# A change to a kernel

A Trainium2 kernel in Tile for eight cores. Each change is traced through the code before it is run; then its result is given, and at the end why.

## The reference

~~~python
import jax, jax.numpy as jnp
from jax import lax
import numpy as np
D_MODEL = 4096
BATCH = 1
SEQ = 256
DEPTH = 1
D_MIX = D_MODEL
W_LRU = D_MIX // 2
W_ATT = D_MIX - W_LRU
LRU_BLOCKS = 16
LRU_BW = W_LRU // LRU_BLOCKS
CONV_W = 4
C_RG = 8.0
N_HEADS = 16
HEAD_DIM = W_ATT // N_HEADS
GRID_W = 64
WIN_R = 8
WIN_C = 16
EPS = 1e-6
D_IN = 2 * W_LRU + 4 * W_ATT
kernel_name = "hybrid_rglru_natten_parallel_heads"
def rms_norm(x, g):
    x32 = x.astype(jnp.float32)
    y = x32 * lax.rsqrt(jnp.mean(x32 * x32, axis=-1, keepdims=True) + EPS)
    return (y * g.astype(jnp.float32)).astype(x.dtype)
def _lin_combine(left, right):
    a_l, b_l = left
    a_r, b_r = right
    return a_l * a_r, a_r * b_l + b_r
def rglru_bidir(xa, conv_w, conv_b, wa, ba, wx, bx, lam):
    B, S, W = xa.shape
    xp = jnp.pad(xa, ((0, 0), (CONV_W // 2, CONV_W - 1 - CONV_W // 2), (0, 0)))
    xc = sum(xp[:, j:j + S] * conv_w[j] for j in range(CONV_W)) + conv_b
    xb = xc.reshape(B, S, LRU_BLOCKS, LRU_BW)
    r = jax.nn.sigmoid((jnp.einsum('bsnk,enkj->ebsnj', xb, wa).reshape(2, B, S, W)
                        + ba[:, None, None]).astype(jnp.float32))
    i = jax.nn.sigmoid((jnp.einsum('bsnk,enkj->ebsnj', xb, wx).reshape(2, B, S, W)
                        + bx[:, None, None]).astype(jnp.float32))
    log_a = -C_RG * r * jax.nn.softplus(-lam.astype(jnp.float32))[:, None, None]
    a = jnp.exp(log_a)
    b = jnp.sqrt(-jnp.expm1(2.0 * log_a)) * (i * xc.astype(jnp.float32)[None])
    _, h_f = lax.associative_scan(_lin_combine, (a[0], b[0]), axis=1)
    _, h_b = lax.associative_scan(_lin_combine, (a[1], b[1]), axis=1, reverse=True)
    return (h_f + h_b).astype(xa.dtype)
def neighbourhood_attention(q, k, v, rpb):
    B, S, H, Dh = q.shape
    rows = S // GRID_W
    kr = min(WIN_R, rows)
    kc = WIN_C
    scale = Dh ** -0.5
    qg = q.reshape(B, rows, GRID_W, H, Dh)
    kg = k.reshape(B, rows, GRID_W, H, Dh)
    vg = v.reshape(B, rows, GRID_W, H, Dh)
    col = jnp.arange(GRID_W)
    c_start = jnp.clip(col - kc // 2, 0, GRID_W - kc)
    col_idx = c_start[:, None] + jnp.arange(kc)
    col_off = col_idx - col[:, None] + (WIN_C - 1)
    def row_block(args):
        r, q_row = args
        r_start = jnp.clip(r - kr // 2, 0, rows - kr)
        row_idx = r_start + jnp.arange(kr)
        ridx = row_idx[:, None, None]
        cidx = col_idx[None]
        kb = kg[:, ridx, cidx]
        vb = vg[:, ridx, cidx]
        row_off = row_idx - r + (WIN_R - 1)
        bias = rpb[:, row_off[:, None, None], col_off[None]]
        bias = jnp.transpose(bias, (0, 2, 1, 3)).astype(jnp.float32)
        s = jnp.einsum('bchd,bkcwhd->bhckw', q_row, kb).astype(jnp.float32) * scale + bias
        p = jax.nn.softmax(s.reshape(B, H, GRID_W, kr * kc), axis=-1)
        p = p.reshape(B, H, GRID_W, kr, kc).astype(v.dtype)
        return jnp.einsum('bhckw,bkcwhd->bchd', p, vb)
    out = lax.map(row_block, (jnp.arange(rows), jnp.moveaxis(qg, 1, 0)))
    return jnp.moveaxis(out, 0, 1).reshape(B, S, H * Dh)
def hybrid_layer(x, cond, norm_g, w_ada, b_ada, w_in, conv_w, conv_b, lru_wa, lru_ba,
                 lru_wx, lru_bx, lru_lambda, rpb, gn_lru, gn_att, w_out):
    B, S, D = x.shape
    mod = cond @ w_ada + b_ada
    shift, scl, gate = jnp.split(mod, 3, axis=-1)
    h = rms_norm(x, norm_g) * (1.0 + scl[:, None]) + shift[:, None]
    p = h @ w_in
    cuts = [W_LRU, 2 * W_LRU, 2 * W_LRU + W_ATT, 2 * W_LRU + 2 * W_ATT, 2 * W_LRU + 3 * W_ATT]
    xa, ga, q, k, v, gb = jnp.split(p, cuts, axis=-1)
    ya = rglru_bidir(xa, conv_w, conv_b, lru_wa, lru_ba, lru_wx, lru_bx, lru_lambda)
    ya = rms_norm(ya, gn_lru) * jax.nn.silu(ga)
    yb = neighbourhood_attention(q.reshape(B, S, N_HEADS, HEAD_DIM),
                                 k.reshape(B, S, N_HEADS, HEAD_DIM),
                                 v.reshape(B, S, N_HEADS, HEAD_DIM), rpb)
    yb = rms_norm(yb, gn_att) * jax.nn.silu(gb)
    y = jnp.concatenate([ya, yb], axis=-1) @ w_out
    return x + gate[:, None] * y
def setup_float32(seed: int = 0) -> dict:
    key = jax.random.key(0)
    ks = jax.random.split(key, 20)
    nrm = jax.random.normal
    f32 = jnp.float32
    u = jax.random.uniform(ks[12], (DEPTH, 2, W_LRU), f32, 0.9, 0.999)
    a0 = u ** (1.0 / C_RG)
    return {
        "x": nrm(ks[0], (BATCH, SEQ, D_MODEL), f32),
        "c": nrm(ks[1], (BATCH, D_MODEL), f32),
        "norm_g": 1.0 + 0.01 * nrm(ks[2], (DEPTH, D_MODEL), f32),
        "w_ada": nrm(ks[3], (DEPTH, D_MODEL, 3 * D_MODEL), f32) * (0.5 * D_MODEL ** -0.5),
        "b_ada": 0.01 * nrm(ks[4], (DEPTH, 3 * D_MODEL), f32),
        "w_in": nrm(ks[5], (DEPTH, D_MODEL, D_IN), f32) * D_MODEL ** -0.5,
        "conv_w": nrm(ks[6], (DEPTH, CONV_W, W_LRU), f32) * CONV_W ** -0.5,
        "conv_b": 0.01 * nrm(ks[7], (DEPTH, W_LRU), f32),
        "lru_wa": nrm(ks[8], (DEPTH, 2, LRU_BLOCKS, LRU_BW, LRU_BW), f32) * LRU_BW ** -0.5,
        "lru_ba": 0.01 * nrm(ks[9], (DEPTH, 2, W_LRU), f32),
        "lru_wx": nrm(ks[10], (DEPTH, 2, LRU_BLOCKS, LRU_BW, LRU_BW), f32) * LRU_BW ** -0.5,
        "lru_bx": 0.01 * nrm(ks[11], (DEPTH, 2, W_LRU), f32),
        "lru_lambda": jnp.log(a0) - jnp.log1p(-a0),
        "rpb": 0.1 * nrm(ks[13], (DEPTH, N_HEADS, 2 * WIN_R - 1, 2 * WIN_C - 1), f32),
        "gn_lru": 1.0 + 0.01 * nrm(ks[14], (DEPTH, W_LRU), f32),
        "gn_att": 1.0 + 0.01 * nrm(ks[15], (DEPTH, W_ATT), f32),
        "w_out": nrm(ks[16], (DEPTH, D_MIX, D_MODEL), f32) * D_MIX ** -0.5,
        "final_g": 1.0 + 0.01 * nrm(ks[17], (D_MODEL,), f32),
    }
def reference_float32(x, c, norm_g, w_ada, b_ada, w_in, conv_w, conv_b, lru_wa, lru_ba, lru_wx,
              lru_bx, lru_lambda, rpb, gn_lru, gn_att, w_out, final_g):
    cond = jax.nn.silu(c)
    for l in range(DEPTH):
        x = hybrid_layer(x, cond, norm_g[l], w_ada[l], b_ada[l], w_in[l], conv_w[l], conv_b[l],
                         lru_wa[l], lru_ba[l], lru_wx[l], lru_bx[l], lru_lambda[l], rpb[l],
                         gn_lru[l], gn_att[l], w_out[l])
    return rms_norm(x, final_g)
_drawn_inputs = setup_float32
def setup_float32(seed=0):
    import zlib
    import numpy as np
    out = dict(_drawn_inputs(seed))
    spreads = {}
    factors = {'norm_g': 8.0,
     'b_ada': 6.088,
     'conv_b': 8.0,
     'lru_wa': 3.927,
     'lru_ba': 64.0,
     'lru_bx': 64.0,
     'rpb': 7.263,
     'gn_lru': 62.898,
     'gn_att': 62.475,
     'final_g': 31.851}
    for name, (base, spread) in spreads.items():
        noise = np.random.default_rng([zlib.crc32(name.encode()), seed]).standard_normal(out[name].shape)
        drawn = base * np.exp(spread * noise) if base else spread * noise
        out[name] = __import__('jax').numpy.asarray(drawn.astype(out[name].dtype))
    for name, factor in factors.items():
        out[name] = (out[name] * factor).astype(out[name].dtype)
    return out
def setup_inputs():
    return {k: jnp.asarray(v).astype(jnp.bfloat16) for k, v in setup_float32(0).items()}
def reference(**inputs):
    out = reference_float32(**{k: v.astype(jnp.float32) for k, v in inputs.items()})
    return jax.tree.map(lambda v: v.astype(jnp.bfloat16), out)
~~~

## The kernel

This version passes the check below.

~~~python
import contextlib
import numpy as np
import ml_dtypes
import concourse.tile as tile
import concourse.bass as bass
from concourse import mybir
from concourse.replica_groups import get_dma_mask_from_physical, logical_to_physical_core_id
BF = mybir.dt.bfloat16
F32 = mybir.dt.float32
AF = mybir.ActivationFunctionType
ALU = mybir.AluOpType
AX = mybir.AxisListType
CORES = ("core_a", "core_b", "hbm")
GROUPS = [list(range(8))]
NEG = -1e30
EPS = 1e-6
def input_shard_spec():
    return {
        "conv_w": (None, None, CORES),
        "conv_b": (None, CORES),
        "lru_wa": (None, None, CORES, None, None),
        "lru_ba": (None, None, CORES),
        "lru_wx": (None, None, CORES, None, None),
        "lru_bx": (None, None, CORES),
        "lru_lambda": (None, None, CORES),
        "rpb": (None, CORES, None, None),
        "gn_lru": (None, CORES),
        "gn_att": (None, CORES),
        "w_out": (None, None, CORES),
        "final_g": (CORES,),
    }
def _tables():
    ident = np.eye(128, dtype=np.float32)
    mask = np.zeros((128, 64), np.float32)
    for p in range(128):
        c = 63 - p % 64
        s = min(max(c - 8, 0), 48)
        row = np.full(64, NEG, np.float32)
        row[s:s + 16] = 0.0
        mask[p] = row
    return np.concatenate([ident, mask], axis=1).astype(ml_dtypes.bfloat16)
def kernel(tc, ins, outs):
    nc = tc.nc
    st = contextlib.ExitStack()
    with st:
        sb = st.enter_context(tc.sbuf_pool(name="sb", bufs=1))
        wp = st.enter_context(tc.sbuf_pool(name="wp", bufs=10))
        ps = st.enter_context(tc.psum_pool(name="ps", bufs=1))
        dr = st.enter_context(tc.tile_pool(name="dr", bufs=1, space=bass.MemoryType.DRAM))
        st.enter_context(tc.manual_schedule())
        _body(tc, nc, ins, outs, sb, wp, ps, dr)
def _body(tc, nc, ins, outs, sb, wp, ps, dr):
    x = ins["x"][0]
    w_in = ins["w_in"][0].rearrange("(k p) c -> p k c", p=128)
    w_ada = ins["w_ada"][0].rearrange("(d p) c -> p d c", p=128)
    w_out = ins["w_out"][0].rearrange("(k p) c -> p k c", p=128)
    out = outs[0][0]
    SYNC = mybir.DependencyInfo(mybir.DependencyClass.Sync, mybir.DependencyReason.DATA)
    table = nc.inline_tensor(_tables(), name="const_table")
    COL0 = {"xa": 0, "ga": 2048, "q": 4096, "k": 6144, "v": 8192, "gb": 10240}
    SECS = ("xa", "q", "k", "v", "ga", "gb")
    big = []
    def load(out_ap, in_ap, kib):
        d = nc.sync.dma_start(out=out_ap, in_=in_ap)
        ahead = 0
        for prev, size in reversed(big):
            ahead += size
            if ahead >= 1000:
                tc.add_manual_dep(d.ins, prev.ins.name, SYNC, reason="throttle")
                break
        big.append((d, kib))
        return d
    def wtile(name):
        return wp.tile([128, 4112], BF, name=name, tag="w")[:, 0:4096]
    xt = [sb.tile([128, 4112], BF, name=f"xt{t}", tag="b8", bufs=3) for t in range(2)]
    stA = sb.tile([128, 128], BF, name="stA")
    stB = sb.tile([64, 128], BF, name="stB")
    tabs = sb.tile([128, 192], BF, name="tabs")
    load(xt[0][:, 0:2048], x[0:128, 0:2048], 0)
    load(xt[0][:, 2048:4096], x[0:128, 2048:4096], 0)
    nc.scalar.dma_start(out=tabs[:], in_=table[:, :])
    nc.scalar.dma_start(out=stA[96:128, :], in_=ins["c"][0].rearrange("(r q) -> r q", q=128))
    nc.scalar.dma_start(out=stA[64:96, :], in_=ins["norm_g"][0].rearrange("(r q) -> r q", q=128))
    nc.scalar.dma_start(out=stA[0:64, :], in_=ins["b_ada"][0, 0:8192].rearrange("(r q) -> r q", q=128))
    load(xt[1][:, 0:2048], x[128:256, 0:2048], 256)
    load(xt[1][:, 2048:4096], x[128:256, 2048:4096], 256)
    pid = nc.sync.partition_id()
    pid_a = nc.scalar.partition_id()
    pid_g = nc.gpsimd.partition_id()
    wa_t, win_t = {}, {}
    def load_ada(c):
        for s in (1, 0):
            w = wtile("wa").rearrange("p (d e) -> p d e", d=4)
            for d in range(4):
                load(w[:, d:d + 1], w_ada[:, bass.ds(pid * 4 + d, 1), s * 4096 + c * 1024:s * 4096 + (c + 1) * 1024], 256)
            wa_t[c, s] = w
    def load_quarter(c, names):
        w = wtile("wq").rearrange("p (s k e) -> p s k e", s=2, k=8)
        for i, s in enumerate(names):
            for k in range(0, 8, 4):
                load(w[:, i, k:k + 4], w_in[:, c * 8 + k:c * 8 + k + 4, bass.ds(pid * 256 + COL0[s], 256)], 256)
            for k in range(8):
                win_t[s, c * 8 + k] = w[:, i, k, :]
    halves = {}
    def load_half(s, ks=range(0, 16, 4)):
        if s not in halves:
            halves[s] = wtile("wh").rearrange("p (k e) -> p k e", k=16)
        w = halves[s]
        for k in ks:
            load(w[:, k:k + 4], w_in[:, 16 + k:20 + k, bass.ds(pid * 256 + COL0[s], 256)], 256)
        for k in range(16):
            win_t[s, 16 + k] = w[:, k, :]
    nc.vector.memset(stB[:], 0.0)
    ones = sb.tile([128, 128], BF, name="ones")
    nc.vector.memset(ones[:], 1.0)
    half = sb.tile([128, 2], F32, name="half")
    junk = sb.tile([128, 1], F32, name="junk")
    nc.vector.memset(half[:], -0.5)
    epsc = sb.tile([128, 1], F32, name="epsc")
    nc.vector.memset(epsc[:], EPS)
    rp = sb.tile([14, 128], BF, name="rp")
    nc.vector.memset(rp[:], 0.0)
    xpad = sb.tile([128, 2, 259], F32, name="xpad")
    nc.vector.memset(xpad[:], 0.0)
    rows = {}
    pos = [0]
    def srow(name, ap, n, eng=nc.gpsimd):
        rows[name] = pos[0]
        eng.dma_start(out=stB[pos[0]:pos[0] + n, :], in_=ap)
        pos[0] += n
    srow("bgt", ins["b_ada"][0, bass.ds(pid_g * 512 + 8192, 512)].rearrange("(r q) -> r q", q=128), 4)
    srow("fg", ins["final_g"][:].rearrange("(r q) -> r q", q=128), 4)
    srow("cw", ins["conv_w"][0].rearrange("t (n q) -> (t n) q", q=128), 8)
    srow("cb", ins["conv_b"][0].rearrange("(n q) -> n q", q=128), 2)
    srow("ba", ins["lru_ba"][0].rearrange("e (n q) -> (e n) q", q=128), 4)
    srow("bx", ins["lru_bx"][0].rearrange("e (n q) -> (e n) q", q=128), 4)
    srow("lam", ins["lru_lambda"][0].rearrange("e (n q) -> (e n) q", q=128), 4)
    ident = tabs[:, 0:128]
    maskneg = tabs[0:64, 128:192]
    flip = sb.tile([64, 192], BF, name="flip")
    nc.vector.memset(flip[:], 0.0)
    nc.vector.tensor_copy(flip[:, 64:128], tabs[0:64, 63::-1])
    load_ada(0)
    load_quarter(0, ("xa", "q"))
    nc.sync.dma_start(out=rp[0:7, 48:79], in_=ins["rpb"][0, 0, 4:11, :])
    nc.sync.dma_start(out=rp[7:14, 48:79], in_=ins["rpb"][0, 1, 4:11, :])
    load_ada(1)
    rpd = dr.tile([14, 128], BF, name="rpd")
    nc.sync.dma_start(out=rpd[:], in_=rp[:])
    srow("gl", ins["gn_lru"][0].rearrange("(n q) -> n q", q=128), 2, nc.sync)
    srow("ga", ins["gn_att"][0].rearrange("(n q) -> n q", q=128), 2, nc.sync)
    load_quarter(0, ("k", "v"))
    load_quarter(0, ("ga", "gb"))
    lw = {}
    hm = [sb.tile([64, 7, 64], BF, name=f"hm{h}") for h in range(2)]
    rpa = rpd[:]
    def bank(tag, shape, name, dtype=F32):
        return ps.tile(shape, dtype, name=name, tag=tag, bufs=1)
    xT = sb.tile([128, 32, 256], F32, name="xT", tag="t32")
    hT = sb.tile([128, 32, 256], BF, name="hT")
    hflat = hT[:].rearrange("p k t -> p (k t)")
    ssx = sb.tile([128, 2, 2], F32, name="ssx")
    rsx = sb.tile([128, 2], F32, name="rsx")
    dgx = sb.tile([128, 2, 2, 128], BF, name="dgx")
    xres = sb.tile([128, 2, 512], BF, name="xres")
    def xstat(t):
        nc.scalar.activation(hflat[:, t * 4096:t * 4096 + 2048], xt[t][:, 0:2048], AF.Square, accum_out=ssx[:, t, 0:1])
        nc.vector.scalar_tensor_tensor(hflat[:, t * 4096 + 2048:(t + 1) * 4096], xt[t][:, 2048:4096], 1.0, xt[t][:, 2048:4096], ALU.mult, ALU.mult, accum_out=ssx[:, t, 1:2])
        r1 = rsx[:, t:t + 1]
        nc.vector.tensor_add(r1, ssx[:, t, 0:1], ssx[:, t, 1:2])
        nc.vector.tensor_scalar(r1, r1, 1.0 / 4096, EPS, ALU.mult, ALU.add)
        nc.gpsimd.tensor_tensor(r1, r1, half[:, 0:1], ALU.pow)
    def xdiag(t):
        r1 = rsx[:, t:t + 1]
        nc.vector.tensor_scalar(dgx[:, t, 0, :], ident, r1, None, ALU.mult)
        nc.vector.scalar_tensor_tensor(dgx[:, t, 1, :], ident, r1, dgx[:, t, 0, :], ALU.mult, ALU.subtract)
    xstat(0)
    xdiag(0)
    xstat(1)
    def keep_warm(n):
        wup = bank("tp", [128, 128], "wup")
        for i in range(n):
            nc.tensor.matmul(wup[:], lhsT=ones[:], rhs=ones[:], start=True, stop=True)
    keep_warm(64)
    colA = bank("gv", [128, 128], "colA", BF)
    nc.tensor.transpose(colA[:], stA[:], ident)
    condb = sb.tile([128, 32], BF, name="condb")
    nc.scalar.activation(condb[:], colA[:, 96:128], AF.Silu)
    condm = sb.tile([128, 4], BF, name="condm")
    nc.scalar.copy(condm[:], condb[:, bass.ds(pid_a * 4, 4)])
    gcol = sb.tile([128, 32], F32, name="gcol")
    nc.vector.tensor_copy(gcol[:], colA[:, 64:96])
    bmod = sb.tile([128, 4, 16], F32, name="bmod")
    nc.vector.tensor_scalar(bmod[:, :, 0:8], colA[:, 32:64].rearrange("p (c k) -> p c k", c=4), 1.0, 0.125, ALU.add, ALU.mult)
    nc.vector.tensor_scalar(bmod[:, :, 8:16], colA[:, 0:32].rearrange("p (c k) -> p c k", c=4), 0.125, None, ALU.mult)
    def xtrans(t, g):
        tp = bank("a_" + SECS[g % 6], [128, 4, 128], "tpx")
        for i in range(4):
            xs = xt[t][:, (g * 4 + i) * 128:(g * 4 + i + 1) * 128]
            nc.tensor.matmul(tp[:, i, :], lhsT=xs, rhs=dgx[:, t, 0, :], start=True, stop=False)
            nc.tensor.matmul(tp[:, i, :], lhsT=xs, rhs=dgx[:, t, 1, :], start=False, stop=True)
        if g % 2 == 0:
            nc.scalar.copy(xT[:, g * 4:(g + 1) * 4, t * 128:(t + 1) * 128], tp[:])
        else:
            nc.vector.tensor_copy(xT[:, g * 4:(g + 1) * 4, t * 128:(t + 1) * 128], tp[:])
    def gemv(gv, c, s):
        for d in range(4):
            for j in range(8):
                o = (1 - s) * 8 + j
                nc.tensor.matmul(gv[:, o:o + 1], lhsT=wa_t[c, s][:, d, j * 128:(j + 1) * 128], rhs=condm[:, d:d + 1],
                                 start=(s == 1 and d == 0 and j == 0), stop=(s == 0 and d == 3 and j == 7), skip_group_check=True)
    incs = {}
    mas = [sb.tile([128, 8, 16], F32, name=f"ma{c}") for c in range(4)]
    mst = contextlib.ExitStack()
    mcc = mst.enter_context(tc.collective(replica_groups=GROUPS, shared_outs=[m[:] for m in mas], sems=4))
    def mod_send(c, gv):
        part = sb.tile([128, 16], F32, name=f"part{c}")
        nc.vector.tensor_add(part[:], gv[:], bmod[:, c, :])
        incs[c] = mcc.remote_dma_broadcast_einops(mas[c][:], part[:], remote_sem=mcc.sems[c], repeat="R p f -> S p R f")
    def modulate(c):
        red = sb.tile([128, 16], F32, name=f"red{c}")
        mcc.wait_inc(mcc.sems[c], incs[c], acquire=[mas[c][:]])
        nc.vector.tensor_reduce(red[:], mas[c][:].rearrange("p r f -> p f r"), AX.X, ALU.add)
        nc.vector.tensor_mul(red[:, 0:8], red[:, 0:8], gcol[:, c * 8:(c + 1) * 8])
        for j in range(8):
            kt = c * 8 + j
            if j % 3 == 2 or j == 7:
                nc.scalar.activation(hT[:, kt, :], xT[:, kt, :], AF.Identity, scale=red[:, j:j + 1], bias=red[:, 8 + j:9 + j])
            else:
                nc.vector.tensor_scalar(hT[:, kt, :], xT[:, kt, :], red[:, j:j + 1], red[:, 8 + j:9 + j], ALU.mult, ALU.add)
    for g in range(4):
        xtrans(0, g)
    xdiag(1)
    for g in range(4, 8):
        xtrans(0, g)
    gv = bank("gv", [128, 16], "gv")
    for g in range(2):
        xtrans(1, g)
    gemv(gv, 0, 1)
    xtrans(1, 2)
    gemv(gv, 0, 0)
    mod_send(0, gv)
    for g in range(3, 8):
        xtrans(1, g)
    for t in range(2):
        nc.scalar.copy(xres[:, t, :], xt[t][:, bass.ds(pid_a * 512, 512)])
    accs = {}
    def section(s, ks):
        if s not in accs:
            accs[s] = bank("a_" + s, [128, 2, 256], "acc_" + s)
        for kt in ks:
            for i in range(2):
                wt = win_t[s, kt]
                a = accs[s][:, i, :]
                fl = dict(start=(kt == 0 and i == 0), stop=(kt == 31), skip_group_check=True)
                if s == "v":
                    nc.tensor.matmul(a, lhsT=hT[:, kt, i * 128:(i + 1) * 128], rhs=wt, **fl)
                else:
                    nc.tensor.matmul(a, lhsT=wt[:, i * 128:(i + 1) * 128], rhs=hT[:, kt, :], **fl)
    load_quarter(1, ("xa", "q"))
    load_ada(2)
    load_quarter(1, ("k", "v"))
    load_half("xa", (0, 4))
    load_ada(3)
    load_quarter(1, ("ga", "gb"))
    load_half("xa", (8, 12))
    for nm in ("lru_wa", "lru_wx"):
        w = sb.tile([128, 4, 128], BF, name=nm)
        load(w[:], ins[nm][0].rearrange("e n k j -> k (e n) j"), 240)
        lw[nm] = w
    def load_bias(h):
        hsrc = bass.AP(tensor=rpa.tensor, offset=rpa.offset + h * 7 * 128, ap=[[1, 64], [128, 7], [1, 64]])
        load(hm[h][:], hsrc, 105)
    load_half("q")
    for i in range(4):
        load_half("k", (4 * i,))
        if i % 2 == 0:
            load_bias(i // 2)
    load_half("ga")
    for s in ("v", "gb"):
        load_half(s)
    def gemv_send(c):
        gv = bank("gv", [128, 16], "gv")
        gemv(gv, c, 1)
        gemv(gv, c, 0)
        mod_send(c, gv)
    keep_warm(8)
    modulate(0)
    section("xa", range(0, 8))
    section("q", range(0, 8))
    gemv_send(1)
    for s in ("k", "v", "ga"):
        section(s, range(0, 8))
    section("gb", range(0, 8))
    modulate(1)
    section("xa", range(8, 16))
    colB = bank("tp", [128, 64], "colB", BF)
    nc.tensor.transpose(colB[:], stB[:], ident[0:64, 0:64])
    cols = sb.tile([128, 64], F32, name="cols")
    nc.vector.tensor_copy(cols[:], colB[:])
    def col(name, i=0, n=1):
        return cols[:, rows[name] + i:rows[name] + i + n]
    sp = sb.tile([128, 4], F32, name="sp")
    sp2 = sb.tile([128, 4], F32, name="sp2")
    nc.scalar.activation(sp[:], col("lam", 0, 4), AF.Abs)
    nc.scalar.activation(sp[:], sp[:], AF.Exp, scale=-1.0)
    nc.scalar.activation(sp[:], sp[:], AF.Ln, bias=1.0)
    nc.vector.tensor_scalar(sp2[:], col("lam", 0, 4), -1.0, 0.0, ALU.mult, ALU.max)
    nc.vector.tensor_add(sp[:], sp[:], sp2[:])
    m4 = sb.tile([128, 4], F32, name="m4")
    p2 = sb.tile([128, 4], F32, name="p2")
    nc.vector.tensor_scalar(m4[:], sp[:], -4.0, None, ALU.mult)
    nc.vector.tensor_scalar(p2[:], sp[:], 2.0, None, ALU.mult)
    bh = sb.tile([128, 8], F32, name="bh")
    nc.vector.tensor_scalar(bh[:], cols[:, rows["ba"]:rows["ba"] + 8], 0.5, None, ALU.mult)
    dgf = sb.tile([128, 4, 128], BF, name="dgf", tag="dg")
    for j in range(4):
        nc.vector.tensor_scalar(dgf[:, j, :], ident, col("fg", j), None, ALU.mult)
    section("q", range(8, 16))
    gemv_send(2)
    for s in ("k", "v"):
        section(s, range(8, 16))
    fgp = bank("tp", [128, 512], "fgp")
    nc.tensor.matmul(fgp[:], lhsT=ones[:], rhs=dgf[:].rearrange("p a b -> p (a b)"), start=True, stop=True)
    fgb = sb.tile([128, 512], BF, name="fgb")
    nc.vector.tensor_copy(fgb[:], fgp[:])
    modulate(2)
    section("xa", range(16, 24))
    gemv_send(3)
    section("ga", range(8, 16))
    section("gb", range(8, 16))
    modulate(3)
    mst.close()
    section("xa", range(24, 32))
    xc = sb.tile([128, 2, 256], F32, name="xc")
    xb = sb.tile([128, 2, 256], BF, name="xb")
    for n in range(2):
        nc.scalar.copy(xpad[:, n, 2:258], accs["xa"][:, n, :])
    for n in range(2):
        nc.vector.tensor_scalar(xc[:, n, :], xpad[:, n, 0:256], col("cw", n), col("cb", n), ALU.mult, ALU.add)
        for tap in range(1, 4):
            nc.vector.scalar_tensor_tensor(xc[:, n, :], xpad[:, n, tap:tap + 256], col("cw", tap * 2 + n), xc[:, n, :], ALU.mult, ALU.add)
        nc.vector.tensor_copy(xb[:, n, :], xc[:, n, :])
    section("q", range(16, 28))
    QS = 128.0 ** -0.5
    qT = sb.tile([128, 2, 2, 256], BF, name="qT")
    kT = sb.tile([128, 2, 2, 256], BF, name="kT")
    lt = sb.tile([128, 2, 4, 2, 256], F32, name="lt", tag="t32")
    def gates(n):
        thr, thi, av, tv = (lt[:, n, i] for i in range(4))
        for gi, (nm, dst, tag) in enumerate((("lru_wa", thr, "a_xa"), ("lru_wx", thi, "tp"))):
            gp = bank(tag, [128, 2, 256], "gp")
            for e in range(2):
                nc.tensor.matmul(gp[:, e, :], lhsT=lw[nm][:, e * 2 + n, :], rhs=xb[:, n, :], start=True, stop=True)
            for e in range(2):
                b = gi * 4 + e * 2 + n
                nc.scalar.activation(dst[:, e, :], gp[:, e, :], AF.Tanh, scale=0.5, bias=bh[:, b:b + 1])
        for e in range(2):
            k = e * 2 + n
            nc.scalar.activation(tv[:, e, :], thr[:, e, :], AF.Tanh, scale=p2[:, k:k + 1], bias=p2[:, k:k + 1])
        for e in range(2):
            k = e * 2 + n
            nc.scalar.activation(av[:, e, :], thr[:, e, :], AF.Exp, scale=m4[:, k:k + 1], bias=m4[:, k:k + 1])
        nc.vector.scalar_tensor_tensor(thi, thi, 1.0, xc[:, n:n + 1, :].to_broadcast([128, 2, 256]), ALU.add, ALU.mult)
    hh = sb.tile([128, 2, 2, 256], F32, name="hh")
    def lru_pre(n, eng):
        thr, thi, av, tv = (lt[:, n, i] for i in range(4))
        if eng is nc.vector:
            eng.scalar_tensor_tensor(thi, av, 1.0, thi, ALU.add, ALU.mult)
        else:
            eng.tensor_scalar(thr, av, 1.0, None, ALU.add)
            eng.tensor_tensor(thi, thi, thr, ALU.mult)
    def lru_post(n, eng):
        thr, thi, av, tv = (lt[:, n, i] for i in range(4))
        eng.tensor_tensor(tv, tv, thi, ALU.mult)
    def scans(n):
        thr, thi, av, tv = (lt[:, n, i] for i in range(4))
        nc.vector.tensor_tensor_scan(hh[:, 0, n, :], av[:, 0, :], tv[:, 0, :], 0.0, ALU.mult, ALU.add)
        nc.vector.tensor_tensor_scan(hh[:, 1, n, ::-1], av[:, 1, ::-1], tv[:, 1, ::-1], 0.0, ALU.mult, ALU.add)
    gates(0)
    section("q", range(28, 32))
    section("k", range(16, 18))
    gates(1)
    nc.vector.tensor_scalar(qT[:, 0], accs["q"][:], QS, None, ALU.mult)
    nc.vector.scalar_tensor_tensor(qT[:, 1], accs["q"][:], QS, qT[:, 0], ALU.mult, ALU.subtract)
    lru_pre(1, nc.gpsimd)
    lru_pre(0, nc.vector)
    for n in range(2):
        nc.scalar.activation(lt[:, n, 3], lt[:, n, 3], AF.Sqrt)
    section("k", range(18, 32))
    for h in range(2):
        nc.vector.tensor_add(hm[h][:], hm[h][:], maskneg[:, None, :].to_broadcast([64, 7, 64]))
    nc.vector.tensor_copy(kT[:, 0], accs["k"][:])
    nc.vector.tensor_sub(kT[:, 1], accs["k"][:], kT[:, 0])
    lru_post(1, nc.gpsimd)
    lru_post(0, nc.vector)
    scans(0)
    nc.vector.tensor_add(hh[:, 0, 0], hh[:, 0, 0], hh[:, 1, 0])
    ya = hh[:, 0]
    def silu2(nm):
        th = sb.tile([128, 2, 256], BF, name="th" + nm)
        sg = sb.tile([128, 2, 256], BF, name="sg" + nm)
        nc.scalar.activation(th[:], accs[nm][:], AF.Tanh, scale=0.5)
        nc.vector.scalar_tensor_tensor(sg[:], th[:], 1.0, accs[nm][:], ALU.add, ALU.mult)
        return sg
    stp = {}
    def stats(s, nm):
        s2 = sb.tile([128, 2, 256], BF, name="s2" + nm)
        nc.scalar.activation(s2[:], s, AF.Square)
        stp[nm] = bank("gv", [128, 2], "st" + nm)
        for t in range(2):
            for n in range(2):
                nc.tensor.matmul(stp[nm][:, t:t + 1], lhsT=s2[:, n, t * 128:(t + 1) * 128], rhs=ones[:, 0:1], start=(n == 0), stop=(n == 1))
    section("ga", range(16, 32))
    scans(1)
    nc.vector.tensor_add(hh[:, 0, 1], hh[:, 0, 1], hh[:, 1, 1])
    sg_a = silu2("ga")
    section("v", range(16, 32))
    stats(ya, "a")
    ally = {}
    def exchange(nm, y, g, sg, st):
        pay = sb.tile([128, 514], BF, name="pay" + nm)
        for n in range(2):
            nc.vector.scalar_tensor_tensor(pay[:, n * 256:(n + 1) * 256], y[:, n, :], col(g, n), sg[:, n, :], ALU.mult, ALU.mult)
        nc.vector.tensor_copy(pay[:, 512:514], stp[st][:])
        al = sb.tile([128, 8, 514], BF, name="all" + nm, tag="b8", bufs=3)
        with tc.collective(replica_groups=GROUPS, shared_outs=[al[:]], sems=1) as cc:
            inc = cc.remote_dma_broadcast_einops(al[:], pay[:], remote_sem=cc.sems[0], repeat="R p f -> S p R f")
            cc.wait_inc(cc.sems[0], inc, acquire=[al[:]])
        ally[nm] = al
    exchange("ga", ya, "gl", sg_a, "a")
    vv = sb.tile([128, 2, 256], BF, name="vv")
    nc.scalar.copy(vv[:], accs["v"][:])
    wo, gtw = [], []
    for q in range(4):
        w = wtile("wo").rearrange("p (k e) -> p k e", k=8)
        for a in range(0, 8, 2):
            load(w[:, a:a + 2, :], w_out[:, q * 8 + a:q * 8 + a + 2, :], 256)
        wo.append(w)
    for hf in range(2):
        for q in range(2):
            w = wtile("wg").rearrange("p (k e) -> p k e", k=16)
            for a, b in ((0, 4), (4, 8), (8, 12), (12, 16)) if (hf, q) != (1, 1) else ((0, 4), (4, 8), (8, 12), (12, 14), (14, 16)):
                load(w[:, a:b, :], w_ada[:, q * 16 + a:q * 16 + b, bass.ds(pid * 512 + 8192 + hf * 256, 256)], (b - a) * 64)
            gtw.append(w)
    za = [wp.tile([128, 4112], BF, name=f"za{t}", tag="w").rearrange("p (r c) -> p r c", r=8) for t in range(2)]
    nc.gpsimd.memset(za[0], 1.0)
    P = sb.tile([128, 4, 256], BF, name="P")
    mx = sb.tile([128, 4], F32, name="mx")
    sm = sb.tile([128, 4], F32, name="sm")
    Ss = []
    for h in range(2):
        S = bank(("a_q", "a_k")[h], [128, 2, 256], "S")
        for t in range(2):
            for rr in range(2):
                m0 = 3 - rr - 2 * t
                nc.tensor.matmul(S[:, t, :], lhsT=flip[:, 64 - rr * 64:192 - rr * 64], rhs=hm[h][:, m0:m0 + 4, :].rearrange("p a b -> p (a b)"),
                                 start=(t == 0 and rr == 0), stop=False, skip_group_check=True)
        for t in range(2):
            ts_ = slice(t * 128, (t + 1) * 128)
            for i, (a, b) in enumerate(((0, 0), (1, 0), (0, 1))):
                nc.tensor.matmul(S[:, t, :], lhsT=qT[:, a, h, ts_], rhs=kT[:, b, h, :], start=False, stop=(i == 2), skip_group_check=True)
        Ss.append(S)
    for h in range(2):
        nc.vector.tensor_reduce(mx[:, 2 * h:2 * h + 2], Ss[h][:], AX.X, ALU.max, negate=True)
    for h in range(2):
        for t in range(2):
            i = 2 * h + t
            nc.scalar.activation(P[:, i, :], Ss[h][:, t, :], AF.Exp, bias=mx[:, i:i + 1], accum_out=sm[:, i:i + 1])
    nc.vector.reciprocal(sm[:], sm[:])
    for i in range(4):
        nc.vector.tensor_scalar(P[:, i, :], P[:, i, :], sm[:, i:i + 1], None, ALU.mult)
    section("gb", range(16, 30))
    PT = sb.tile([128, 2, 2, 256], BF, name="PT")
    pt = bank("tp", [128, 2, 2, 256], "pt", BF)
    for h in range(2):
        for kt in range(2):
            for t in range(2):
                nc.tensor.transpose(pt[:, h, kt, t * 128:(t + 1) * 128], P[:, 2 * h + t, kt * 128:(kt + 1) * 128], ident)
    nc.vector.tensor_copy(PT[:], pt[:])
    section("gb", range(30, 32))
    gate_b = silu2("gb")
    def oproj(o, hf, nm, t, ks=range(16)):
        al = ally[nm]
        for kk in ks:
            r, n = kk // 2, kk % 2
            nc.tensor.matmul(o[:], lhsT=al[:, r, n * 256 + t * 128:n * 256 + (t + 1) * 128], rhs=wo[hf * 2 + kk // 8][:, kk % 8, :], start=(kk == 0), stop=(kk == 15))
    def token_scale(hf, nm, f):
        ss = sb.tile([128, 2], F32, name=f"ss{hf}")
        nc.vector.tensor_reduce(ss[:], ally[nm][:, :, 512:514].rearrange("p r t -> p t r"), AX.X, ALU.add)
        nc.vector.tensor_scalar(ss[:], ss[:], (0.25 if hf == 0 else 1.0) / 2048, EPS, ALU.mult, ALU.add)
        nc.gpsimd.tensor_tensor(ss[:], ss[:], half[:], ALU.pow)
        nc.vector.tensor_scalar(ss[:], ss[:], f, None, ALU.mult)
        return ss
    def gate_gemv(hf, ks):
        for d in ks:
            for j in range(2):
                nc.tensor.matmul(gvg[:, hf * 2 + j:hf * 2 + j + 1], lhsT=gtw[hf * 2 + d // 16][:, d % 16, j * 128:(j + 1) * 128], rhs=condb[:, d:d + 1],
                                 start=False, stop=(hf == 1 and d == 23 and j == 1), skip_group_check=True)
    gbp = [None, None]
    def gate_rows(hf, ks):
        for d in ks:
            if d == 24:
                gbp[hf] = bank("a_gb", [128, 256], "gbp1")
            nc.tensor.matmul(gbp[hf][:], lhsT=condrep[:, d - 24, :], rhs=gtw[hf * 2 + d // 16][:, d % 16, :], start=(d == 24), stop=(d == 31), skip_group_check=True)
    dgts = {}
    def gate_diag(hf):
        gt = sb.tile([128, 2], F32, name=f"gt{hf}")
        nc.vector.tensor_copy(gt[:], gvg[:, hf * 2:hf * 2 + 2])
        dgts[hf] = sb.tile([128, 2, 128], BF, name=f"dgt{hf}")
        for j in range(2):
            nc.vector.tensor_scalar(dgts[hf][:, j, :], ident, gt[:, j:j + 1], None, ALU.mult)
    def gate_spread(hf):
        if hf == 0:
            gbp[hf] = bank("a_ga", [128, 256], "gbp0")
        nc.tensor.matmul(gbp[hf][:], lhsT=ones[:], rhs=dgts[hf][:].rearrange("p a b -> p (a b)"), start=(hf == 0), stop=(hf == 0), skip_group_check=True)
    zvs = {}
    def zmul(hf, t):
        cs = slice(hf * 256, (hf + 1) * 256)
        zvs[hf, t] = sb.tile([128, 256], BF, name=f"zv{hf}{t}")
        nc.vector.tensor_mul(zvs[hf, t][:], u[t][:, cs], gbp[hf][:])
    def zrest(hf, t):
        cs = slice(hf * 256, (hf + 1) * 256)
        zv = zvs[hf, t]
        zj = sb.tile([128, 256], BF, name=f"zj{hf}{t}")
        nc.vector.tensor_add(zv[:], zv[:], xres[:, t, cs])
        with nc.allow_low_precision(reason="two partial sums of squares per core, rounded once for the exchange"):
            nc.scalar.activation(zj[:], zv[:], AF.Square, accum_out=za[t][:, 0, 512 + hf:513 + hf])
        nc.vector.tensor_mul(za[t][:, 0, cs], zv[:], fgb[:, cs])
    o = [[bank("a_" + SECS[t], [128, 512], f"o0{t}") for t in range(2)], None]
    fin = sb.tile([128, 4, 512], F32, name="fin", tag="t32")
    yA = [fin[:, t] for t in range(2)]
    u = [fin[:, 2 + t] for t in range(2)]
    oproj(o[0][0], 0, "ga", 0, range(0, 2))
    yb = bank("a_v", [128, 2, 256], "yb")
    for h in range(2):
        for kt in range(2):
            nc.tensor.matmul(yb[:, h, :], lhsT=vv[:, kt, h * 128:(h + 1) * 128], rhs=PT[:, h, kt, :], start=(kt == 0), stop=(kt == 1))
    oproj(o[0][0], 0, "ga", 0, range(2, 6))
    stats(yb[:], "b")
    exchange("gb", yb, "ga", gate_b, "b")
    nc.gpsimd.memset(za[1], 1.0)
    o[1] = [bank("a_" + SECS[2 + t], [128, 512], f"o1{t}") for t in range(2)]
    condrep = sb.tile([128, 8, 128], BF, name="condrep")
    nc.vector.tensor_copy(condrep[:], condb[:, 24:32].rearrange("p (d o) -> p d o", o=1).to_broadcast([128, 8, 128]))
    sA = token_scale(0, "ga", 0.25)
    oproj(o[0][0], 0, "ga", 0, range(6, 8))
    oproj(o[0][1], 0, "ga", 1, range(0, 8))
    gvg = bank("gv", [128, 4], "gvg")
    nc.tensor.matmul(gvg[:], lhsT=stB[0:4, :], rhs=ident[0:4, 0:4], start=True, stop=False, skip_group_check=True)
    nc.scalar.activation(junk[:], epsc[:], AF.Sqrt)
    for t in range(2):
        oproj(o[0][t], 0, "ga", t, range(8, 16))
        nc.scalar.activation(yA[t], o[0][t][:], AF.Copy, scale=sA[:, t:t + 1])
    zst = contextlib.ExitStack()
    zcc = zst.enter_context(tc.collective(replica_groups=GROUPS, shared_outs=za, sems=4))
    sB = token_scale(1, "gb", 0.5)
    oproj(o[1][0], 1, "gb", 0)
    nc.vector.scalar_tensor_tensor(u[0], o[1][0][:], sB[:, 0:1], yA[0], ALU.mult, ALU.add)
    gate_gemv(0, range(0, 16))
    oproj(o[1][1], 1, "gb", 1, range(0, 8))
    gate_gemv(0, range(16, 32))
    gate_diag(0)
    oproj(o[1][1], 1, "gb", 1, range(8, 16))
    gate_spread(0)
    gate_gemv(1, range(0, 24))
    nc.vector.scalar_tensor_tensor(u[1], o[1][1][:], sB[:, 1:2], yA[1], ALU.mult, ALU.add)
    zmul(0, 0)
    gate_diag(1)
    zrest(0, 0)
    gate_rows(1, range(24, 30))
    gate_spread(1)
    gate_rows(1, range(30, 32))
    zmul(0, 1)
    zrest(0, 1)
    zmul(1, 0)
    zrest(1, 0)
    zmul(1, 1)
    zrest(1, 1)
    for arm in tc.SwitchCoreId([mybir.EngineType.Pool], n=128):
        rank = arm.logical % 8
        home = logical_to_physical_core_id(arm.logical - rank)
        if rank == 0:
            total = sum(get_dma_mask_from_physical(logical_to_physical_core_id(arm.logical + k), home).bit_count() for k in range(1, 8))
            zcc.wait_entry_barrier(synchronizes=[])
            for i in (0, 2, 1, 3):
                zcc.wait_inc(zcc.sems[i], total, acquire=[za[i // 2]])
            continue
        for i in (0, 2, 1, 3):
            cs = (slice(0, 256), slice(256, 514))[i % 2]
            zcc.remote_dma(za[i // 2][:, rank, cs], za[i // 2][:, 0, cs], remote_sem=zcc.sems[i], pid=home % 8, routing_id=arm.pa.rid,
                           dma_engine_mask=get_dma_mask_from_physical(arm.pa.phys, home))
    for t in range(2):
        rz = sb.tile([128, 1], F32, name=f"rz{t}")
        nc.vector.tensor_reduce(rz[:], za[t][:, :, 512:514], AX.XY, ALU.add)
        nc.scalar.activation(rz[:], rz[:], AF.Sqrt, scale=1.0 / 4096, bias=epsc[:])
        nc.vector.reciprocal(rz[:], rz[:])
        for r0, r1 in ((0, 1), (1, 3), (3, 8)) if t == 0 else ((0, 4), (4, 8)):
            nc.vector.tensor_scalar(za[t][:, r0:r1, 0:512], za[t][:, r0:r1, 0:512], rz[:], None, ALU.mult)
            nc.sync.dma_start(out=out[t * 128:(t + 1) * 128, r0 * 512:r1 * 512].rearrange("p (r c) -> p r c", r=r1 - r0), in_=za[t][:, r0:r1, 0:512])
    zst.close()
~~~

## The check

Each version is built for the chip and then run in the instruction-level simulator with its race detector on. The run must end, and the outputs must be finite and agree with the reference within bounds. A version can fail by a data race, a semaphore race, a deadlock, NaN or inf, wrong values, a read of memory that it has not written, or a refusal by the build. The simulator fills memory that was never written with NaN and refuses most reads of bytes that still belong to an earlier tile. Tile gives a tile its slot at its first write; tiles of one tag take their slots in the order in which the code first writes them, while other ready work may be reordered; a deadlock over slots is found when the kernel is built.

## Change 1, to the kernel above

~~~diff
--- before.py
+++ after.py
@@ -135,6 +135,10 @@
     srow("ba", ins["lru_ba"][0].rearrange("e (n q) -> (e n) q", q=128), 4)
     srow("bx", ins["lru_bx"][0].rearrange("e (n q) -> (e n) q", q=128), 4)
     srow("lam", ins["lru_lambda"][0].rearrange("e (n q) -> (e n) q", q=128), 4)
+    nc.gpsimd.dma_start(out=rp[0:7, 48:79], in_=ins["rpb"][0, 0, 4:11, :])
+    nc.gpsimd.dma_start(out=rp[7:14, 48:79], in_=ins["rpb"][0, 1, 4:11, :])
+    srow("gl", ins["gn_lru"][0].rearrange("(n q) -> n q", q=128), 2, nc.gpsimd)
+    srow("ga", ins["gn_att"][0].rearrange("(n q) -> n q", q=128), 2, nc.gpsimd)
     ident = tabs[:, 0:128]
     maskneg = tabs[0:64, 128:192]
     flip = sb.tile([64, 192], BF, name="flip")
@@ -142,13 +146,8 @@
     nc.vector.tensor_copy(flip[:, 64:128], tabs[0:64, 63::-1])
     load_ada(0)
     load_quarter(0, ("xa", "q"))
-    nc.sync.dma_start(out=rp[0:7, 48:79], in_=ins["rpb"][0, 0, 4:11, :])
-    nc.sync.dma_start(out=rp[7:14, 48:79], in_=ins["rpb"][0, 1, 4:11, :])
     load_ada(1)
     rpd = dr.tile([14, 128], BF, name="rpd")
-    nc.sync.dma_start(out=rpd[:], in_=rp[:])
-    srow("gl", ins["gn_lru"][0].rearrange("(n q) -> n q", q=128), 2, nc.sync)
-    srow("ga", ins["gn_att"][0].rearrange("(n q) -> n q", q=128), 2, nc.sync)
     load_quarter(0, ("k", "v"))
     load_quarter(0, ("ga", "gb"))
     lw = {}
@@ -178,7 +177,7 @@
     xdiag(0)
     xstat(1)
     def keep_warm(n):
-        wup = bank("tp", [128, 128], "wup")
+        wup = bank("gv", [128, 128], "wup")
         for i in range(n):
             nc.tensor.matmul(wup[:], lhsT=ones[:], rhs=ones[:], start=True, stop=True)
     keep_warm(64)
@@ -193,16 +192,21 @@
     bmod = sb.tile([128, 4, 16], F32, name="bmod")
     nc.vector.tensor_scalar(bmod[:, :, 0:8], colA[:, 32:64].rearrange("p (c k) -> p c k", c=4), 1.0, 0.125, ALU.add, ALU.mult)
     nc.vector.tensor_scalar(bmod[:, :, 8:16], colA[:, 0:32].rearrange("p (c k) -> p c k", c=4), 0.125, None, ALU.mult)
+    tps = {}
     def xtrans(t, g):
-        tp = bank("a_" + SECS[g % 6], [128, 4, 128], "tpx")
+        tag = {(1, 6): "tp", (1, 7): "a_gb"}.get((t, g), "a_" + SECS[g % 6])
+        tp = tps[t, g] = bank(tag, [128, 4, 128], "tpx")
         for i in range(4):
             xs = xt[t][:, (g * 4 + i) * 128:(g * 4 + i + 1) * 128]
             nc.tensor.matmul(tp[:, i, :], lhsT=xs, rhs=dgx[:, t, 0, :], start=True, stop=False)
             nc.tensor.matmul(tp[:, i, :], lhsT=xs, rhs=dgx[:, t, 1, :], start=False, stop=True)
+        if (t, g) not in ((1, 6), (1, 7)):
+            xcopy(t, g)
+    def xcopy(t, g):
         if g % 2 == 0:
-            nc.scalar.copy(xT[:, g * 4:(g + 1) * 4, t * 128:(t + 1) * 128], tp[:])
+            nc.scalar.copy(xT[:, g * 4:(g + 1) * 4, t * 128:(t + 1) * 128], tps[t, g][:])
         else:
-            nc.vector.tensor_copy(xT[:, g * 4:(g + 1) * 4, t * 128:(t + 1) * 128], tp[:])
+            nc.vector.tensor_copy(xT[:, g * 4:(g + 1) * 4, t * 128:(t + 1) * 128], tps[t, g][:])
     def gemv(gv, c, s):
         for d in range(4):
             for j in range(8):
@@ -242,8 +246,6 @@
     mod_send(0, gv)
     for g in range(3, 8):
         xtrans(1, g)
-    for t in range(2):
-        nc.scalar.copy(xres[:, t, :], xt[t][:, bass.ds(pid_a * 512, 512)])
     accs = {}
     def section(s, ks):
         if s not in accs:
@@ -286,9 +288,14 @@
         mod_send(c, gv)
     keep_warm(8)
     modulate(0)
+    for g in (6, 7):
+        xcopy(1, g)
+    for t in range(2):
+        nc.scalar.copy(xres[:, t, :], xt[t][:, bass.ds(pid_a * 512, 512)])
     section("xa", range(0, 8))
     section("q", range(0, 8))
     gemv_send(1)
+    nc.gpsimd.dma_start(out=rpd[:], in_=rp[:])
     for s in ("k", "v", "ga"):
         section(s, range(0, 8))
     section("gb", range(0, 8))
@@ -320,15 +327,15 @@
     gemv_send(2)
     for s in ("k", "v"):
         section(s, range(8, 16))
-    fgp = bank("tp", [128, 512], "fgp")
-    nc.tensor.matmul(fgp[:], lhsT=ones[:], rhs=dgf[:].rearrange("p a b -> p (a b)"), start=True, stop=True)
-    fgb = sb.tile([128, 512], BF, name="fgb")
-    nc.vector.tensor_copy(fgb[:], fgp[:])
     modulate(2)
     section("xa", range(16, 24))
     gemv_send(3)
     section("ga", range(8, 16))
     section("gb", range(8, 16))
+    fgp = bank("tp", [128, 512], "fgp")
+    nc.tensor.matmul(fgp[:], lhsT=ones[:], rhs=dgf[:].rearrange("p a b -> p (a b)"), start=True, stop=True)
+    fgb = sb.tile([128, 512], BF, name="fgb")
+    nc.vector.tensor_copy(fgb[:], fgp[:])
     modulate(3)
     mst.close()
     section("xa", range(24, 32))
~~~

### Trace

1. Hunks in order.
 - `srow` area: the two `rp` loads from `rpb` and the `gl`/`ga` rows of `stB` move to `nc.gpsimd`, ahead of `load_ada(0)`.
 - After `load_quarter(0, ("xa", "q"))`: the sync versions go, and so does `nc.sync.dma_start(out=rpd[:], in_=rp[:])`. The `dr.tile` call for `rpd` stays.
 - `keep_warm`: the bank tag goes from `tp` to `gv`.
 - `xtrans`: groups (1,6) and (1,7) use tags `tp` and `a_gb`, and their copies move into `xcopy`.
 - The `xres` copies move from after the transposes to after `modulate(0)`, together with `xcopy(1, 6)` and `xcopy(1, 7)`.
 - The `rpd` write returns as `nc.gpsimd.dma_start(out=rpd[:], in_=rp[:])`, after `gemv_send(1)`.
 - `fgp`/`fgb` move from before `modulate(2)` to just before `modulate(3)`.

2. `srow` rows. Positions run: bgt 0 to 4, fg 4 to 8, cw 8 to 16, cb 16 to 18, ba 18 to 22, bx 22 to 26, lam 26 to 30, gl 30 to 32, ga 32 to 34. These are the old values, since gl and ga were also last before. `stB` has 64 rows and its memset stands above. `colB` transposes `stB` much later. The rows are unaffected.

3. `rp` loads. Does the zero fill precede them? `nc.vector.memset(rp[:], 0.0)` stands above the `srow` calls, and the overlap of rows 0 to 13, columns 48 to 78 is a tracked write after write. Both sides are bf16, so no cast is involved, and a plain DMA from GpSimd is legal. Destination 7x31 and source 7x31 agree. Closed by the memset line.

4. `keep_warm` on `gv`. The first call writes `wup` [128,128] F32, 512 bytes, in one bank. `colA` follows on the same tag and takes the slot after the 64 matmuls; both are TensorE work. `gv` for chunk 0 comes after `colA`'s readers (`condb`, `gcol`, `bmod`). The second call, `keep_warm(8)`, takes the slot after `mod_send(0, gv)` has read it with `tensor_add`. `gemv_send(1)` then allocates the tag again. `wup` is never read, so nothing waits on a missing reader.

5. Banks of the delayed groups. The tags are a_xa, a_q, a_k, a_v, a_ga, a_gb, gv and tp: eight banks, with no growth. For t=1: g=0 a_xa, g=1 a_q, up to g=5 a_gb; then g=6 takes `tp` and g=7 takes `a_gb`. Group (1,7) must wait for the copy of (1,5), which `xtrans(1,5)` issues at once, since only (1,6) and (1,7) are excluded. `tp` has no earlier tile now that `keep_warm` has left it. Next users: `section("gb", range(0, 8))` on `a_gb` and `colB` on `tp`. Both come after the `xcopy` loop in the code.
 Could that loop deadlock? `modulate(0)` on ScalarE and VectorE waits for the remote sums sent by `mod_send(0, gv)`, which stands before groups 3 to 7 and needs neither copy. No cycle.

6. Data for `hT`. Groups 6 and 7 of t=1 fill `xT[:, 24:32, 128:256]`. `modulate(0)` reads kt 0 to 7, `modulate(1)` 8 to 15, `modulate(2)` 16 to 23 and `modulate(3)` 24 to 31. The copies stand before `modulate(1)`, so the only reader, `modulate(3)`, follows them. Names: `tps[t, g]` is set inside `xtrans` before any `xcopy`.

7. `xres`. It is read only in `zrest`. The late copy still reads `xt[t]`, whose `b8` tag has 3 buffers: `xt0`, `xt1`, then `allga` takes the third and `allgb` reuses the first. All of that is far below the moved lines.

8. `fgp`. Its source `dgf` is built after `colB`. `tp` goes colB, fgp, then the `lru_wx` bank in `gates(0)`. The order holds, and `fgb` is read only in `zrest`.

9. `rpd`: who writes it before the first read? Its reader is `load_bias(h)`: `hsrc = bass.AP(tensor=rpa.tensor, offset=rpa.offset + h * 7 * 128, ...)` followed by `load(hm[h][:], hsrc, 105)` on the sync queue. The calls sit in `for i in range(4): load_half("k", (4 * i,))`, with `load_bias(0)` at i=0 and `load_bias(1)` at i=2. That loop is untouched and lies after `load_half("q")` and before `def gemv_send`, hence before `keep_warm(8)`, `modulate(0)` and `gemv_send(1)`. The new `rpd` write is traced only after `gemv_send(1)`.
 So in trace order both reads of `rpd` come first and the write comes afterwards. Formerly the write stood right after `rpd` was created, ahead of both reads, and gave them a read-after-write wait.

10. Does anything else make the reads late enough? Dependencies follow trace order. A tracked read before the write creates a write-after-read edge: the GpSimd DMA waits for the reads, and the reads wait for nothing. For h=0 the access reaches elements 0 to 63+6*128+63 = 894; for h=1 it starts at 896 and reaches 1790. Both lie within 14*128 = 1792, all of it unwritten. The `load` throttle adds edges only to earlier big loads, never to a later GpSimd DMA.

11. Could the edge reverse into a deadlock instead? `load_half("k")` is the 17th tile of tag `w` (ada0 2, xa/q 3, ada1 5, k/v 6, ga/gb 7, xa/q 8, ada2 10, k/v 11, half xa 12, ada3 14, ga/gb 15, half q 16, half k 17). With 10 slots it needs tile 7, freed by `section("gb", range(0, 8))`. That section needs `modulate(0)` and the PE queue past `gemv_send(1)`, whose send is traced before the `rpd` DMA. Nothing there waits for the `rpd` write, so the waits are acyclic. That late slot delays the read in time, but it does not order it after the write.

12. Consequence. `hm[h]` takes unwritten DRAM, is added to `maskneg`, and enters S through `flip`, so the NaN fill would reach the softmax. The read itself is what is met first. The hand-built AP names the tile's tensor directly; how the builder treats a read of a tile with no earlier write is not shown. Were the access untracked, the read and write would be unordered.

13. Ranking. The moved `rpd` write is the only fault; steps 2 to 8 close. A read of never-written DRAM holds on every schedule with tracked edges. An untracked race or a refusal at build are weaker alternatives. The forecast is a failure by reading `rpd` before anything has been written to it.

Verdict before the run: it reads memory that it has not written, or goes out of bounds (chance of passing: 3 in 100).

### Result

The version produced NaN or inf.

~~~text
concourse.bass_interp.WorkerFailure: Worker process crashed during simulation: 1 (exit code 1), 2 (exit code 1), 3 (exit code 1), 4 (exit code 1), 5 (exit code 1), 6 (exit code 1), 7 (exit code 1), 8 (exit code 1)
Worker 1 raised bass_rust.NonfiniteError: rpd_177 has 28672 nan elements, 100%
(The other workers' errors are in this exception's `raised`, and on stderr.)
~~~

## Trying a fix

Step 9 found this fault. Worker 1 reports `rpd_177` with 28672 nan elements, 100%: nothing of the DRAM tile `rpd` was written when it was read. The write has to be traced before `load_bias`; it can stay on `nc.gpsimd` there, off the sync queue.

~~~diff
--- before.py
+++ after.py
@@ -271,4 +271,5 @@
         load(w[:], ins[nm][0].rearrange("e n k j -> k (e n) j"), 240)
         lw[nm] = w
+    nc.gpsimd.dma_start(out=rpd[:], in_=rp[:])
     def load_bias(h):
         hsrc = bass.AP(tensor=rpa.tensor, offset=rpa.offset + h * 7 * 128, ap=[[1, 64], [128, 7], [1, 64]])
@@ -296,5 +297,4 @@
     section("q", range(0, 8))
     gemv_send(1)
-    nc.gpsimd.dma_start(out=rpd[:], in_=rp[:])
     for s in ("k", "v", "ga"):
         section(s, range(0, 8))
~~~

Both bias reads now follow the write in trace order and wait for it. For its data the write waits only for the two `rp` loads and the memset, and it stands behind `mod_send(0, gv)` on GpSimd, whose inputs come from sync loads issued before the bias loads, so no cycle forms. No tile or bank is added. The remaining risk is a second fault in the moved `xcopy`, `keep_warm` or `fgp` lines, which the NaN stop could have hidden. Chance of passing: 90 in 100.

The patched version passed the check.

The run confirms that the write traced before `load_bias` cures the fault with the moved hunks in place; it was not run on a chip. The bias loads now wait on GpSimd, and the late write position is given up. 28672 is 64 x 7 x 64, one head's read with overlaps repeated; `rpd` holds 1792 elements. "whose inputs come from sync loads" is incomplete: `condm` and `bmod` come from `stA`, loaded on `nc.scalar`.

## Why change 1 failed

The deciding rule is Tile's tracking: dependencies follow trace order, so a read traced before the first write gets no wait on it, on any schedule. Before the change the sync write stood ahead of both reads and gave them a read-after-write wait.

The run would be harmed on a chip too: stale DRAM bytes would reach S as the attention bias. What those bytes would be is not run.

The trace in hindsight. The trace reached the real cause; steps 9 and 10 decide the case and hold. Only the verdict's label differs from the result's, since the simulator reported this read of unwritten DRAM as nonfinite values.

The result settles step 12's doubt about the hand-built AP this far: the build accepted it, and the simulator met the NaN in `rpd` itself, where a race or a refusal had been the alternatives. The patched version keeps the moved `rp` loads, banks, `xcopy`, `xres` and `fgp` lines, and passes with them together, which agrees with steps 2 to 8; no run tested one of these hunks alone.

To carry over. When a change moves the write of a DRAM scratch tile, find every read of that tile, including those through a hand-built access pattern over its `tensor`, and check that the write still precedes them in trace order; a read traced first gets no wait on the write.
